# A change to a kernel

A Trainium2 kernel in raw Bass. Each change is traced through the code before it is run; then its result is given, and at the end why.

## The inputs

From the reference program:

~~~python
D_MODEL = 1024
BATCH = 1
SEQ = 1024
DEPTH = 2
DEC_BATCH = 1
DEC_SEQ = 32
PAST_LEN = 1024
CHUNK = 64
HEAD_DIM = 64
A_HEADS = 8
A_KV = 2
A_GROUP = A_HEADS // A_KV
IDX_HEADS = 4
IDX_DIM = 64
IDX_SCALE = (IDX_DIM ** -0.5) * (IDX_HEADS ** -0.5)
TOPK_MAX = 256
Q_BLOCK = 128
B_HEADS = 4
B_KV = 1
B_GROUP = B_HEADS // B_KV
WINDOW = 128
WIN_CHUNKS = WINDOW // CHUNK
M_HEADS = 4
N_MEM = 256
ROPE_THETA = 10000.0
EPS = 1e-6
A_W = A_HEADS * HEAD_DIM
B_W = B_HEADS * HEAD_DIM
M_W = M_HEADS * HEAD_DIM
MIX_W = A_W + B_W + M_W
IN_WIDTHS = (A_W, A_KV * HEAD_DIM, A_KV * HEAD_DIM, IDX_HEADS * IDX_DIM, IDX_DIM, IDX_HEADS,
             B_W, B_KV * HEAD_DIM, B_KV * HEAD_DIM, M_W, MIX_W)
IN_W = sum(IN_WIDTHS)
kernel_name = "hybrid_stream_dsa_swa_sink_mem_step"
_drawn_inputs = setup_inputs
def setup_inputs(seed: int = 0) -> dict:
    key = jax.random.key(seed)
    ks = jax.random.split(key, 18)
    f32 = jnp.float32
    nrm = lambda k, shape, scale: (jax.random.normal(k, shape, f32) * scale).astype(f32)
    return {
        "x_prompt": nrm(ks[0], (BATCH, SEQ, D_MODEL), 1.0),
        "x_sample": nrm(ks[1], (DEC_BATCH, DEC_SEQ, D_MODEL), 1.0),
        "mem_prompt": nrm(ks[2], (BATCH, N_MEM, D_MODEL), 1.0),
        "cache_a_k": nrm(ks[3], (DEPTH, DEC_BATCH, PAST_LEN, A_KV, HEAD_DIM), 1.0),
        "cache_a_v": nrm(ks[4], (DEPTH, DEC_BATCH, PAST_LEN, A_KV, HEAD_DIM), 1.0),
        "cache_idx_k": nrm(ks[5], (DEPTH, DEC_BATCH, PAST_LEN, IDX_DIM), 1.0),
        "cache_swa_k": nrm(ks[6], (DEPTH, DEC_BATCH, WINDOW, B_KV, HEAD_DIM), 1.0),
        "cache_swa_v": nrm(ks[7], (DEPTH, DEC_BATCH, WINDOW, B_KV, HEAD_DIM), 1.0),
        "cache_mem_k": nrm(ks[8], (DEPTH, DEC_BATCH, N_MEM, M_HEADS, HEAD_DIM), 1.0),
        "cache_mem_v": nrm(ks[9], (DEPTH, DEC_BATCH, N_MEM, M_HEADS, HEAD_DIM), 1.0),
        "g_norm": 1.0 + nrm(ks[10], (DEPTH, D_MODEL), 0.01),
        "w_in": nrm(ks[11], (DEPTH, D_MODEL, IN_W), D_MODEL ** -0.5),
        "sink": nrm(ks[12], (DEPTH, B_HEADS), 0.5),
        "g_mem": 1.0 + nrm(ks[13], (DEPTH, D_MODEL), 0.01),
        "w_mem_kv": nrm(ks[14], (DEPTH, D_MODEL, 2 * M_W), D_MODEL ** -0.5),
        "w_out": nrm(ks[15], (DEPTH, MIX_W, D_MODEL), MIX_W ** -0.5),
        "g_final": 1.0 + nrm(ks[16], (D_MODEL,), 0.01),
    }
def setup_inputs(seed=0):
    import zlib
    import numpy as np
    out = dict(_drawn_inputs(seed))
    spreads = {}
    factors = {'g_norm': 5.248, 'sink': 8.0, 'g_mem': 5.55, 'g_final': 5.716}
    for name, (base, spread) in spreads.items():
        noise = np.random.default_rng([zlib.crc32(name.encode()), seed]).standard_normal(out[name].shape)
        drawn = base * np.exp(spread * noise) if base else spread * noise
        out[name] = __import__('jax').numpy.asarray(drawn.astype(out[name].dtype))
    for name, factor in factors.items():
        out[name] = (out[name] * factor).astype(out[name].dtype)
    return out
~~~

## The kernel

This version passes the check below. Parts that the changes do not touch are left out, as marked.

~~~python
from contextlib import ExitStack
import concourse.bass as bass
from concourse import mybir
ALU = mybir.AluOpType
ACT = mybir.ActivationFunctionType
F32 = mybir.dt.float32
BF16 = mybir.dt.bfloat16
U32 = mybir.dt.uint32
I32 = mybir.dt.int32
AX_X = mybir.AxisListType.X
P = 128
D_MODEL = 1024
KD = D_MODEL // P
SEQ, DEC, PAST, N_MEM, DEPTH = 1024, 32, 1024, 256, 2
CHUNK, HD = 64, 64
NT = SEQ // P
SMP = NT
TILES = NT + 1
NTOK = SEQ + DEC
ROWS = [P] * NT + [DEC]
A_HEADS, A_KV, IDX_HEADS, B_HEADS, M_HEADS = 8, 2, 4, 4, 4
TOPK = min(256, SEQ // 4)
assert TOPK == min(256, (PAST + DEC) // 4)
SM_SCALE = HD ** -0.5
IDX_SCALE = HD ** -0.5 * IDX_HEADS ** -0.5
EPS = 1e-6
NEG = -3.0e38
C_AQ, C_AK, C_AV, C_IQ, C_IK, C_IW, C_BQ, C_BK, C_BV, C_MQ, C_GATE, C_END = (
    0, 512, 640, 768, 1024, 1088, 1092, 1348, 1412, 1476, 1732, 2756)
R_IQ, R_AK, R_IK, R_BQ, R_BK, R_END = 0, 256, 384, 512, 768, 896
NKEYS = [P * (t + 1) for t in range(NT)] + [PAST + DEC]
KEY_OFF = [sum(NKEYS[:t]) for t in range(TILES + 1)]
SEARCHED = [t for t in range(TILES) if NKEYS[t] > TOPK]
NS = len(SEARCHED)
SLOT = [0, 2, 1, 3]
NORMS = TILES + N_MEM // P
BY_ACT = SEARCHED[-3:]
SEARCH_STEPS = 32
CACHE_GROUPS = 6
def item_list():
    return [(t, kind, g) for t in range(TILES) for kind, g in [("B", 0), ("M", 0), ("A", 0), ("A", 1)]]
def keys_of(item):
    t, kind, _ = item
    return NKEYS[t] if kind == "A" else N_MEM if kind == "M" else P if t == 0 else 2 * P if t < SMP else P + DEC
def groups_of(item):
    n = keys_of(item)
    blocks = [(b, min(P, n - b * P)) for b in range(-(-n // P))]
    if item[1] == "M":
        return [[(h, b, w) for h in pair for b, w in blocks] for pair in ((0, 1), (2, 3))]
    return [[(h, b, w) for h in (0, 2, 1, 3)] for b, w in blocks]
def reads_scores(item):
    return item[1] == "M" or (item[1] == "B" and item[0] == SMP)
def score_steps(i):
    return [("QK", i, j) for j in range(4 if ITEMS[i][1] == "A" else 1)]
def attention_steps():
    steps, late = [], None
    def finish(late):
        i, g = late[1:]
        t, kind, kv = ITEMS[i]
        out = [late]
        if g == len(groups_of(ITEMS[i])) - 1:
            if kind == "M":
                out.append(("MIX", t, 1))
            elif (kind, kv) == ("A", 1):
                out.append(("MIX", t, 0))
            elif kind == "B" and t:
                out.append(("OUT", t - 1))
        return out
    for q in score_steps(0):
        steps += [q, ("SCALE",) + q[1:]]
    for i, it in enumerate(ITEMS):
        held = ITEMS[i + 1:i + 2] == [(SMP, "A", 0)]
        nxt = score_steps(i + 1) if i + 1 < len(ITEMS) and not held else []
        groups, given = len(groups_of(it)), 0
        for g in range(groups):
# ... lines 76 to 89 left out
                steps += [q, ("SCALE",) + q[1:]]
    return steps + finish(late) + [("OUT", SMP)]
def plan():
    steps = [("NORM", 0), ("NORM", 1)]
    for t in range(TILES):
        steps.append(("KEYS", t))
        if t + 2 < NORMS:
            steps.append(("NORM", t + 2))
        if t:
            steps.append(("KEYS_T", t - 1))
    steps += [("KEYS_T", SMP)] + [("CACHE", c) for c in range(CACHE_GROUPS)]
    steps += [("MEM", 0), ("MEM", 1), ("MEM_T", 0), ("MEM_T", 1)]
    steps += [("INDEX", t, h) for t in SEARCHED for h in range(IDX_HEADS)]
    steps.append(("TOPK",))
    for t in range(TILES):
        steps += [("QUERIES", t)] + [("COUNT",)] * 2
        if t:
            steps.append(("QUERIES_T", t - 1))
    steps.append(("QUERIES_T", SMP))
    for f in range(KD + 1):
        steps += [("GATE", f)] + [("COUNT",)] * min(3, SEARCH_STEPS - steps.count(("COUNT",)))
    assert steps.count(("COUNT",)) == SEARCH_STEPS
    return steps + attention_steps()
def kv_dmas(b, before):
    return sum(5 if t >= NT - 1 else 3 for t in range(b, before, 2))
def numbered(steps):
    score, turn, att = {}, {}, {}
    u = g = a = 0
# ... lines 118 to 129 left out
ITEMS = item_list()
STEPS = plan()
SCORE_USE, TURN_USE, ATT_GROUP = numbered(STEPS)
QK_STEPS = [s[1:] for s in STEPS if s[0] == "QK"]
SCALE_STEPS = [s[1:] for s in STEPS if s[0] == "SCALE"]
def norm_rows(n):
    return ROWS[n] if n < TILES else P
def turn_use(step, q=0):
    return TURN_USE[step + (("q", q),)]
def hybrid_stream_kernel(nc, x_prompt, x_sample, mem_prompt, cache_a_k, cache_a_v, cache_idx_k,
# ... lines 140 to 143 left out
    with ExitStack() as ctx:
        def sb(name, shape, dt=F32):
            return ctx.enter_context(nc.sbuf_tensor(name, shape, dt))
        first_sem = []
        def sem(name):
            s = ctx.enter_context(nc.semaphore(name))
            first_sem.append(s)
            return s
        score_ps = [ctx.enter_context(nc.psum_tensor(f"score_ps{b}", [P, 1024], F32)) for b in range(2)]
        turn_ps = [ctx.enter_context(nc.psum_tensor(f"turn_ps{b}", [P, 4, P], F32)) for b in range(2)]
        out_a_ps = ctx.enter_context(nc.psum_tensor("out_a_ps", [P, 4, P], F32))
        out_bm_ps = ctx.enter_context(nc.psum_tensor("out_bm_ps", [P, 4, P], F32))
# ... lines 156 to 159 left out
        one = sb("one", [P, 1])
# ... lines 161 to 184 left out
        bias = sb("bias", [P, KEY_OFF[TILES]])
# ... lines 186 to 191 left out
        work = sb("work", [P, 7744])
# ... lines 193 to 197 left out
        raw_turned = work[:, 2112:2112 + R_END]
        query_raw = [work[:, 2112 + 768 * b:2880 + 768 * b] for b in range(2)]
        query_turned = work[:, 5696:6208]
        cache_k_sb = work[:, 3648:4672].rearrange("p (b n) -> p b n", b=NT)
        cache_i_sb = work[:, 4672:5696].rearrange("p (b n) -> p b n", b=NT)
        cache_w_sb = work[:, 5696:5824]
        cache_m_sb = work[:, 5824:6336].rearrange("p (b n) -> p b n", b=2)
# ... lines 205 to 210 left out
        top = [sb(f"top{b}", [P, 8]) for b in range(2)]
        neg_top = [sb(f"neg_top{b}", [P, 4]) for b in range(2)]
        found, bit, trial, flips, kept = (sb(n, [P, NS], U32) for n in ("found", "bit", "trial", "flips", "kept"))
        count, need = (sb(n, [P, NS]) for n in ("count", "need"))
        start_dma = sem("start_dma")
        start_made = sem("start_made")
        rope_loaded = sem("rope_loaded")
# ... lines 218 to 238 left out
        iw_done = sem("iw_done")
        score_added = sem("score_added")
        extra_free = sem("extra_free")
        mask_done = sem("mask_done")
        query_roped = sem("query_roped")
        gate_stored = [sem(f"gate_stored{b}") for b in range(2)]
        neg_top_done = sem("neg_top_done")
# ... lines 246 to 255 left out
        class Order:
            def __init__(self, eng, s):
                self.eng, self.sem, self.n = eng, s, 0
            def link(self, ins):
                self.n += 1
                ins.then_inc(self.sem, 1)
                self.eng.wait_ge(self.sem, self.n)
            def mark(self, ins):
                self.n += 1
                ins.then_inc(self.sem, 1)
                return self.n
        def scores_made(eng, step):
            eng.wait_ge(score_full, SCORE_USE[step] + 1)
        def scores_taken(eng, step):
            u = SCORE_USE[step]
            eng.wait_ge(score_free[u % 2], u // 2 + 1)
        def turn_made(eng, step, q=0):
            eng.wait_ge(turn_full, turn_use(step, q) + 1)
        def turn_taken(eng, step, q=0):
            g = turn_use(step, q)
            eng.wait_ge(turn_free[g % 2], g // 2 + 1)
        def probs_written(eng, i, j):
            if reads_scores(ITEMS[i]):
                scores_taken(eng, ("QK", i, j))
            else:
                before = QK_STEPS[:QK_STEPS.index((i, j)) + 1]
                eng.wait_ge(prob_done, sum(not reads_scores(ITEMS[n]) for n, _ in before))
        def probs_turned(eng, i):
            turn_made(eng, ("PT", i, len(groups_of(ITEMS[i])) - 1))
        def sum_cols(i, j):
            kind, g = ITEMS[i][1:]
            return slice(4 * g + j, 4 * g + j + 1) if kind == "A" else slice(8, 12) if kind == "B" else slice(12, 16)
        def x_rows(t):
            return x_dram[t * P:t * P + ROWS[t], :]
        def rope_rows(ops, eng, x, w, heads, r, t, seq, before, done):
            half = HD // 2
            def table(c0, c1):
                return rope_sb[0:r, t:t + 1, c0:c1].broadcast_to([r, heads, c1 - c0])
# ... lines 294 to 298 left out
            eng.wait_ge(seq, before + 2)
            ops.tensor_tensor(x, x, table(0, HD), ALU.mult).then_inc(seq, 1)
            eng.wait_ge(seq, before + 3)
            ops.tensor_tensor(x, x, w, ALU.add).then_inc(done, 1)
        with nc.Block() as block:
            @block.sync
            def _(sp):
                sp.dma_start(x_dram[0:SEQ, :], x_prompt[0]).then_inc(start_dma, 16)
                sp.dma_start(x_dram[SEQ:NTOK, :], x_sample[0]).then_inc(start_dma, 16)
                sp.dma_start(rope_sb[:, 0:NT, :], rope_table[0:SEQ, :].rearrange("(t p) c -> p t c", p=P)
                             ).then_inc(rope_loaded, 16)
                sp.dma_start(rope_sb[0:DEC, SMP, :], rope_table[SEQ:NTOK, :]).then_inc(rope_loaded, 16)
                sp.wait_ge(start_dma, 32)
                sp.wait_ge(rope_loaded, 32)
            @block.gpsimd
            def _(pool):
                nc.gpsimd.memset(ident[:, :], 0.0).then_inc(start_made, 1)
                nc.gpsimd.memset(half_neg[:, :], -0.5)
                nc.gpsimd.memset(one[:, :], 1.0)
                nc.gpsimd.memset(iw[:, :, :], 0.0)
                nc.gpsimd.memset(sumsq[:, :], 1.0)
                nc.gpsimd.memset(count[:, :], 0.0)
                nc.gpsimd.memset(window_mask[:, :], 0.0).then_inc(start_made, 1)
                pool.wait_ge(start_made, 2)
                nc.gpsimd.affine_select(out=ident[:, :], in_=ident[:, :], compare_op=ALU.not_equal, fill=1.0,
                                        base=0, pattern=[[-1, P]], channel_multiplier=1).then_inc(start_made, 1)
                pool.wait_ge(start_made, 3)
                nc.gpsimd.memset(window_mask[0:CHUNK, 2 * P - CHUNK:], NEG).then_inc(start_made, 1)
                pool.wait_ge(start_made, 4)
                nc.gpsimd.memset(window_mask[CHUNK:P, 0:CHUNK], NEG).then_inc(start_made, 1)
                pool.wait_ge(start_made, 5)
        with nc.Fori(0, DEPTH) as layer:
            with nc.Block() as block:
                @block.sync
                def _(sp):
                    def w_cols(slot, c0, c1):
                        sp.dma_start(w_slot[slot][:, :, 0:c1 - c0],
                                     w_in[layer, :, c0:c1].rearrange("(k p) n -> p k n", p=P)
                                     ).then_inc(w_loaded[slot], 16)
                    def x_load(n):
                        if n >= 2:
                            turn_made(sp, ("NORM", n - 2), 1)
                        src = x_rows(n) if n < TILES else mem_prompt[0, (n - TILES) * P:(n - TILES + 1) * P, :]
                        sp.dma_start(x_sb[n % 2][0:norm_rows(n), :], src).then_inc(x_loaded[n % 2], 16)
                    with nc.allow_non_contiguous_dma("per-feature scales, one per partition"):
                        sp.dma_start(gamma[:, 0, :], g_norm[layer].rearrange("(k p) -> p k", p=P)
# ... lines 345 to 420 left out
                    def tile_load(t):
                        if t < 2:
                            for b in range(2):
                                sp.wait_ge(gate_stored[b], 16 * len(range(b, KD + 1, 2)))
                        else:
                            sp.wait_ge(x_stored[t % 2], 16 * (t // 2))
                            sp.wait_ge(mixed_a, t - 1)
                        sp.dma_start(x_sb[t % 2][0:ROWS[t], :], x_rows(t)).then_inc(x_loaded[t % 2], 16)
                        sp.dma_start(gate_sb[t % 2][:, :, 0:ROWS[t]],
                                     gate_dram[:, :, t * P:t * P + ROWS[t]].rearrange("f p n -> p f n")
                                     ).then_inc(gate_loaded[t % 2], 16)
# ... lines 432 to 442 left out
                def _(pe):
                    def score_buffer(step):
                        u = SCORE_USE[step]
                        if u >= 2:
                            pe.wait_ge(score_free[u % 2], u // 2)
                        return score_ps[u % 2]
                    def turn(step, q, blocks):
                        g = turn_use(step, q)
                        if g >= 2:
                            pe.wait_ge(turn_free[g % 2], g // 2)
                        for i, src in enumerate(blocks):
                            r, c = src.shape[0], src.shape[1]
                            last = nc.tensor.transpose(turn_ps[g % 2][0:c, i, 0:r], src, ident[0:r, 0:r])
                        last.then_inc(turn_full, 1)
                    def project(out, cols, lhs, w, done=None):
                        for k in range(KD):
                            last = nc.tensor.matmul(out[:, 0:cols], lhs(k), w[:, k, 0:cols],
                                                    start=(k == 0), stop=(k == KD - 1))
                        return last
                    for step in STEPS:
# ... lines 463 to 504 left out
                        elif kind == "GATE":
                            f = step[1]
                            for b in range(2):
                                pe.wait_ge(w_loaded[b], 16 * 3)
                            out = score_buffer(step)
                            for c in range(2) if f < KD else range(KD):
# ... lines 511 to 516 left out
                        elif kind == "KEYS_T":
                            t = step[1]
                            pe.wait_ge(rope_done, t + 1)
                            part = [raw[t % 2][0:ROWS[t], P * j:P * (j + 1)] for j in range(7)]
                            turn(step, 0, part[0:4])
                            turn(step, 1, part[4:7])
                        elif kind == "INDEX":
                            t, h = step[1:]
                            if step == ("INDEX", SEARCHED[0], 0):
                                turn_taken(pe, ("KEYS_T", SMP), 0)
                                for c in range(4):
                                    turn_taken(pe, ("CACHE", CACHE_GROUPS - 1 - c))
                            r, half, k0 = ROWS[t], HD * (h % 2), 0 if t < SMP else SEQ
                            out = score_buffer(step)
                            q = iqT[half:half + HD, h // 2, t * P:t * P + r]
                            for c in range(0, NKEYS[t], 512):
# ... lines 533 to 535 left out
                                else:
                                    if h:
                                        pe.wait_ge(extra_free, h)
                                    o = out_bm_ps[0:r, 0, 0:w]
                                last = nc.tensor.matmul(o, q, ikT[half:half + HD, k0 + c:k0 + c + w],
                                                        start=True, stop=True)
                            last.then_inc(score_full, 1)
                        elif kind == "QUERIES_T":
                            t = step[1]
                            pe.wait_ge(query_roped, t + 1)
                            part = [query_raw[t % 2][0:ROWS[t], P * j:P * (j + 1)] for j in range(6)]
                            turn(step, 0, part[0:4])
# ... lines 548 to 626 left out
                        elif kind == "OUT":
                            t = step[1]
                            r = ROWS[t]
                            pe.wait_ge(mixed_bm, t + 1)
                            pe.wait_ge(mixed_a, t + 1)
                            out = score_buffer(step)
                            pe.wait_ge(w_out_loaded, 32)
                            for c in range(2):
                                last = project(out[0:r, 512 * c:512 * (c + 1)], 512,
# ... lines 636 to 638 left out
                def _(act):
                    def scores(step):
                        u = SCORE_USE[step]
                        act.wait_ge(score_full, u + 1)
                        return score_ps[u % 2], score_free[u % 2]
                    def turned(step, q=0):
                        g = turn_use(step, q)
                        act.wait_ge(turn_full, g + 1)
                        return turn_ps[g % 2], turn_free[g % 2]
                    for step in STEPS:
                        kind = step[0]
                        if kind == "NORM":
                            n = step[1]
                            r = norm_rows(n)
                            act.wait_ge(x_loaded[n % 2], 16 * (n // 2 + 1))
                            if n:
                                act.wait_ge(square_done, n)
                            nc.scalar.activation(square_out[0:r, :], x_sb[n % 2][0:r, :], ACT.Square,
                                                 accum_out=sumsq[0:r, n:n + 1]).then_inc(square_done, 1)
                        elif kind == "CACHE":
                            c = step[1]
# ... lines 660 to 689 left out
                            def put(dst, c0, c1):
                                c0, c1 = (c0 - C_AK, c1 - C_AK) if c1 <= C_IK else (c0 + second, c1 + second)
                                return nc.scalar.copy(dst, ps[0:r, c0:c1])
# ... lines 693 to 777 left out
                        elif kind == "PT" and turn_use(step) % 2:
# ... lines 779 to 781 left out
                            if a >= 3:
                                act.wait_ge(pv_done, a - 2)
                            nc.scalar.copy(prob_t[a % 3][0:w, :, 0:r], bank[0:w, :, 0:r]).then_inc(free, 1)
                @block.gpsimd
                def _(pool):
                    for step in STEPS:
                        kind = step[0]
                        if kind == "NORM":
                            n = step[1]
                            r = norm_rows(n)
                            pool.wait_ge(square_done, n + 1)
                            nc.gpsimd.tensor_scalar(meansq[0:r, n:n + 1], sumsq[0:r, n:n + 1], 1.0 / D_MODEL, EPS,
                                                    ALU.mult, ALU.add).then_inc(mean_done, 1)
                            pool.wait_ge(mean_done, n + 1)
                            nc.gpsimd.tensor_tensor(rstd[0:r, n:n + 1], meansq[0:r, n:n + 1], half_neg[0:r, 0:1],
                                                    ALU.pow).then_inc(rstd_done, 1)
                        elif kind == "QUERIES":
                            t = step[1]
                            r = ROWS[t]
                            scores_taken(pool, ("QUERIES", t))
                            q = query_raw[t % 2][0:r, 0:512].rearrange("p (h d) -> p h d", d=HD)
                            w = query_turned[0:r, :].rearrange("p (h d) -> p h d", d=HD)
                            rope_rows(nc.gpsimd, pool, q, w, A_HEADS, r, t, pool_seq, 3 * t, query_roped)
                @block.vector
                def _(dve):
                    order = Order(dve, dve_seq)
                    link = order.link
                    def signal(ins, s, value):
                        ins.then_inc(s, 1)
                        dve.wait_ge(s, value)
                    def scores(step):
                        u = SCORE_USE[step]
                        dve.wait_ge(score_full, u + 1)
                        return score_ps[u % 2], score_free[u % 2]
                    def turned(step, q=0):
                        g = turn_use(step, q)
                        dve.wait_ge(turn_full, g + 1)
                        return turn_ps[g % 2], turn_free[g % 2]
                    def scored(i):
                        t = SEARCHED[i]
                        return bias[0:ROWS[t], KEY_OFF[t]:KEY_OFF[t + 1]]
                    def as_float(bits):
                        link(nc.vector.tensor_scalar(flips[:, :].bitcast(I32), bits.bitcast(I32), 31, -1,
                                                     ALU.arith_shift_right, ALU.bitwise_xor))
                        link(nc.vector.tensor_scalar(flips[:, :].bitcast(I32), flips[:, :].bitcast(I32), -2 ** 31, None,
                                                     ALU.bitwise_or))
                        link(nc.vector.tensor_tensor(flips[:, :], flips[:, :], bits, ALU.bitwise_xor))
                    def top_k():
                        link(nc.vector.memset(found[:, :], 0))
                        link(nc.vector.memset(bit[:, :], 1 << 31))
                        base = order.n
                        per_step = 3 + 1 + NS + 3
                        with dve.Fori(0, 32) as i:
                            search_step(i, base, per_step)
                        order.n = base + 32 * per_step
                        as_float(found[:, :])
                        value = flips[:, :].bitcast(F32)
                        for i, t in enumerate(SEARCHED):
                            link(nc.vector.tensor_scalar(tie_a[0:ROWS[t], 0:NKEYS[t]], scored(i),
                                                         value[0:ROWS[t], i:i + 1], None, ALU.is_gt, ALU.add,
                                                         accum_out=count[0:ROWS[t], i:i + 1]))
                        link(nc.vector.tensor_scalar(need[:, :], count[:, :], -1.0, float(TOPK), ALU.mult, ALU.add))
                        for i, t in enumerate(SEARCHED):
                            r, n = ROWS[t], NKEYS[t]
                            x, v = scored(i), value[0:r, i:i + 1]
                            equal, rank = tie_a[0:r, 0:n], tie_b[0:r, 0:n]
                            link(nc.vector.tensor_scalar(equal, x, v, None, ALU.is_equal))
                            link(nc.vector.tensor_tensor_scan(rank, one[0:r, 0:1].broadcast_to([r, n]), equal, 0.0,
                                                              ALU.mult, ALU.add))
                            link(nc.vector.scalar_tensor_tensor(out=equal, in0=rank, scalar=need[0:r, i:i + 1], in1=equal,
                                                                op0=ALU.is_le, op1=ALU.mult))
                            link(nc.vector.scalar_tensor_tensor(out=equal, in0=x, scalar=v, in1=equal,
                                                                op0=ALU.is_gt, op1=ALU.add))
                            ins = nc.vector.tensor_scalar(x, equal, 1.0, -NEG, ALU.subtract, ALU.mult)
                            link(ins)
                    def search_step(i, base, per_step):
                        seq = [0]
                        def linked(ins):
                            seq[0] += 1
                            ins.then_inc(dve_seq, 1)
                            dve.wait_ge(dve_seq, i * per_step + (base + seq[0]))
                        linked(nc.vector.tensor_tensor(trial[:, :], found[:, :], bit[:, :], ALU.bitwise_or))
                        linked(nc.vector.tensor_scalar(flips[:, :].bitcast(I32), trial[:, :].bitcast(I32), 31, -1,
                                                       ALU.arith_shift_right, ALU.bitwise_xor))
                        linked(nc.vector.tensor_scalar(flips[:, :].bitcast(I32), flips[:, :].bitcast(I32), -2 ** 31, None,
                                                       ALU.bitwise_or))
                        linked(nc.vector.tensor_tensor(flips[:, :], flips[:, :], trial[:, :], ALU.bitwise_xor))
                        value = flips[:, :].bitcast(F32)
                        for c, t in enumerate(SEARCHED):
                            linked(nc.vector.tensor_scalar(tie_a[0:ROWS[t], 0:NKEYS[t]], scored(c),
                                                           value[0:ROWS[t], c:c + 1], None, ALU.is_ge, ALU.add,
                                                           accum_out=count[0:ROWS[t], c:c + 1]))
                        linked(nc.vector.scalar_tensor_tensor(out=kept[:, :], in0=count[:, :], scalar=TOPK - 0.5,
                                                              in1=bit[:, :], op0=ALU.is_ge, op1=ALU.mult))
                        linked(nc.vector.tensor_tensor(found[:, :], found[:, :], kept[:, :], ALU.bitwise_or))
                        linked(nc.vector.tensor_scalar(bit[:, :], bit[:, :], 1, None, ALU.logical_shift_right))
                        assert seq[0] == per_step
                    tie_a, tie_b = relu_sb
                    for step in STEPS:
                        kind = step[0]
                        if kind == "NORM":
                            n = step[1]
                            r = norm_rows(n)
                            dve.wait_ge(rstd_done, n + 1)
                            nc.vector.tensor_scalar(x_sb[n % 2][0:r, :], x_sb[n % 2][0:r, :], rstd[0:r, n:n + 1], None,
                                                    ALU.mult).then_inc(x_normed, 1)
                            if n == 0:
                                dve.wait_ge(params_loaded, 16 * (2 + B_HEADS))
                            for q in range(2):
                                bank, free = turned(step, q)
                                dst = (hT_v[:, 4 * q:4 * q + 4, n * P:n * P + r] if n < TILES else
                                       memhT[:, 4 * q:4 * q + 4, (n - TILES) * P:(n - TILES + 1) * P])
                                g = gamma[:, int(n >= TILES), 4 * q:4 * q + 4].rearrange("p (k a) -> p k a", a=1)
                                nc.vector.tensor_tensor(dst, bank[:, :, 0:r], g.broadcast_to([P, 4, r]), ALU.mult
                                                        ).then_inc(free, 1)
                        elif kind == "KEYS":
                            t = step[1]
                            r = ROWS[t]
                            scores_taken(dve, ("KEYS", t))
# ... lines 901 to 920 left out
                        elif kind == "INDEX":
# ... lines 922 to 924 left out
                            if n > 1024:
                                dve.wait_ge(extra_free, h + 1)
                            else:
                                scores_taken(dve, step)
# ... lines 929 to 942 left out
                                    link(nc.vector.memset(s, 0.0))
                                    link(nc.vector.memset(s[0:CHUNK, NKEYS[t] - CHUNK:], NEG))
                            top_k()
                        elif kind == "QK":
                            i, j = step[1:]
                            t, what, g = ITEMS[i]
                            r, b = ROWS[t], i % 2
# ... lines 950 to 953 left out
                            if what == "A":
# ... lines 955 to 966 left out
                                nc.vector.tensor_scalar(neg_b[0:r, j:j + 1], top_b[0:r, j:j + 1], -SM_SCALE, None,
                                                        ALU.mult).then_inc(neg_top_done, 1)
                                continue
                            w = keys_of(ITEMS[i])
# ... lines 971 to 1042 left out
            def _(sp):
                sp.dma_start(g_final_sb, g_final.rearrange("(a n) -> a n", a=1).broadcast_to([P, D_MODEL])
                             ).then_inc(params_loaded, 16)
                for t in range(TILES + 1):
                    if t < TILES:
                        if t >= 2:
                            sp.wait_ge(x_stored[t % 2], 16 * (t // 2))
                        sp.dma_start(x_sb[t % 2][0:ROWS[t], :], x_rows(t)).then_inc(x_loaded[t % 2], 16)
                    if t:
                        n = t - 1
                        sp.wait_ge(x_added, n + 1)
                        dst = y_prompt[0, n * P:(n + 1) * P, :] if n < SMP else y_sample[0]
                        sp.dma_start(dst, x_sb[n % 2][0:ROWS[n], :]).then_inc(x_stored[n % 2], 16)
                for b in range(2):
                    sp.wait_ge(x_stored[b], 16 * len(range(b, TILES, 2)))
            @block.scalar
            def _(act):
                for t in range(TILES):
                    r = ROWS[t]
                    act.wait_ge(x_loaded[t % 2], 16 * (t // 2 + 1))
                    if t:
                        act.wait_ge(square_done, t)
                    nc.scalar.activation(square_out[0:r, :], x_sb[t % 2][0:r, :], ACT.Square,
                                         accum_out=sumsq[0:r, t:t + 1]).then_inc(square_done, 1)
            @block.gpsimd
            def _(pool):
                for t in range(TILES):
                    r = ROWS[t]
                    pool.wait_ge(square_done, t + 1)
                    nc.gpsimd.tensor_scalar(meansq[0:r, t:t + 1], sumsq[0:r, t:t + 1], 1.0 / D_MODEL, EPS,
                                            ALU.mult, ALU.add).then_inc(mean_done, 1)
                    pool.wait_ge(mean_done, t + 1)
                    nc.gpsimd.tensor_tensor(rstd[0:r, t:t + 1], meansq[0:r, t:t + 1], half_neg[0:r, 0:1],
                                            ALU.pow).then_inc(rstd_done, 1)
            @block.vector
            def _(dve):
                dve.wait_ge(params_loaded, 16)
                for t in range(TILES):
                    r = ROWS[t]
                    dve.wait_ge(rstd_done, t + 1)
                    nc.vector.scalar_tensor_tensor(out=x_sb[t % 2][0:r, :], in0=x_sb[t % 2][0:r, :],
                                                   scalar=rstd[0:r, t:t + 1], in1=g_final_sb[0:r, :],
                                                   op0=ALU.mult, op1=ALU.mult).then_inc(x_added, 1)
_INS = ["x_prompt", "x_sample", "mem_prompt", "cache_a_k", "cache_a_v", "cache_idx_k", "cache_swa_k", "cache_swa_v",
        "cache_mem_k", "cache_mem_v", "g_norm", "w_in", "sink", "g_mem", "w_mem_kv", "w_out", "g_final"]
_OUTS = [(1, SEQ, D_MODEL), (1, DEC, D_MODEL), (DEPTH, 1, SEQ, 2, 64), (DEPTH, 1, SEQ, 2, 64), (DEPTH, 1, SEQ, 64),
# ... lines 1089 to 1091 left out
def rope_constants():
    import numpy as np
    half = HD // 2
    freq = np.float32(10000.0) ** (-np.arange(half, dtype=np.float32) / np.float32(half))
    pos = np.concatenate([np.arange(SEQ), PAST + np.arange(DEC)]).astype(np.float32)
    ang = pos[:, None] * freq[None, :]
    c, s = np.cos(ang), np.sin(ang)
    return np.concatenate([c, c, -s, s], axis=1).astype(np.float32)
def kernel(**inputs):
# ... lines 1101 to 1106 left out
    for name in _INS:
        a = _np.ascontiguousarray(inputs[name])
        arrays[f"in_{name}_dram"] = a
        args.append(nc.dram_tensor(f"in_{name}_dram", a.shape, _mybir.dt.from_np(a.dtype), kind="ExternalInput").ap())
    table = rope_constants()
    arrays["rope_table_dram"] = table
    args.append(nc.dram_tensor("rope_table_dram", table.shape, F32, kind="ExternalInput").ap())
    args.append(nc.dram_tensor("x_scratch", (NTOK, D_MODEL), F32, kind="Internal").ap())
    args.append(nc.dram_tensor("gate_scratch", (KD, P, NTOK), F32, kind="Internal").ap())
    for i, shape in enumerate(_OUTS):
        args.append(nc.dram_tensor(f"out_{i}_dram", shape, F32, kind="ExternalOutput").ap())
# ... lines 1118 to 1121 left out
~~~

## The check

Each version is built for the chip and then run in the instruction-level simulator with its race detector on. The run must end, and the outputs must be finite and agree with the reference within bounds. A version can fail by a data race, a semaphore race, a deadlock, NaN or inf, wrong values, a read of memory that it has not written, or a refusal by the build. The simulator fills memory that was never written with NaN and refuses most reads of bytes that still belong to an earlier tile. The race detector takes semaphore waits and drains, with what follows from them, as order. Queue order serves between TensorE's matmuls and transposes, except in the row-tile case below; on another engine it does not order a compute instruction's write after an earlier compute instruction's read, whatever the distance. It also counts as data races, when nothing orders them, two engines on one PSUM bank and 32-partition quadrant, reads included; two matmuls from different row tiles of one tiling mode into one bank and quadrant; and two Pool instructions in which different Q7 cores both read or both write the same 16 partitions, the cores being counted from each operand's start partition. A wait on an engine's compute instruction covers its earlier compute instructions. Most reads of SBUF or PSUM bytes last written under another tensor's name are refused, padding included.

## Change 1, to the kernel above

~~~diff
--- before.py
+++ after.py
@@ -69,6 +69,8 @@
     for q in score_steps(0):
         steps += [q, ("SCALE",) + q[1:]]
     for i, it in enumerate(ITEMS):
+        if it[1] == "B" and it[0] in SEARCHED:
+            steps.append(("MASK", SEARCHED.index(it[0])))
         held = ITEMS[i + 1:i + 2] == [(SMP, "A", 0)]
         nxt = score_steps(i + 1) if i + 1 < len(ITEMS) and not held else []
         groups, given = len(groups_of(it)), 0
@@ -90,19 +92,18 @@
                 steps += [q, ("SCALE",) + q[1:]]
     return steps + finish(late) + [("OUT", SMP)]
 def plan():
-    steps = [("NORM", 0), ("NORM", 1)]
+    steps = [("SQUARE", 0), ("SQUARE", 1), ("NORM", 0), ("NORM", 1)]
     for t in range(TILES):
-        steps.append(("KEYS", t))
-        if t + 2 < NORMS:
-            steps.append(("NORM", t + 2))
+        steps += [("SQUARE", t + 2), ("KEYS", t), ("NORM", t + 2)]
         if t:
             steps.append(("KEYS_T", t - 1))
-    steps += [("KEYS_T", SMP)] + [("CACHE", c) for c in range(CACHE_GROUPS)]
-    steps += [("MEM", 0), ("MEM", 1), ("MEM_T", 0), ("MEM_T", 1)]
+        steps.append(("ROPE", t))
+    steps += [("CACHE", c) for c in range(CACHE_GROUPS)]
+    steps += [("MEM", 0), ("MEM", 1), ("MEM_T", 0), ("MEM_T", 1), ("KEYS_T", SMP)]
     steps += [("INDEX", t, h) for t in SEARCHED for h in range(IDX_HEADS)]
     steps.append(("TOPK",))
     for t in range(TILES):
-        steps += [("QUERIES", t)] + [("COUNT",)] * 2
+        steps += [("QUERIES", t)] + [("COUNT",)] * 3
         if t:
             steps.append(("QUERIES_T", t - 1))
     steps.append(("QUERIES_T", SMP))
@@ -198,6 +199,7 @@
         raw_turned = work[:, 2112:2112 + R_END]
         query_raw = [work[:, 2112 + 768 * b:2880 + 768 * b] for b in range(2)]
         query_turned = work[:, 5696:6208]
+        signs = [work[:, 3648 + 528 * c:4176 + 528 * c].bitcast(BF16) for c in range(len(BY_ACT))]
         cache_k_sb = work[:, 3648:4672].rearrange("p (b n) -> p b n", b=NT)
         cache_i_sb = work[:, 4672:5696].rearrange("p (b n) -> p b n", b=NT)
         cache_w_sb = work[:, 5696:5824]
@@ -211,7 +213,8 @@
         top = [sb(f"top{b}", [P, 8]) for b in range(2)]
         neg_top = [sb(f"neg_top{b}", [P, 4]) for b in range(2)]
         found, bit, trial, flips, kept = (sb(n, [P, NS], U32) for n in ("found", "bit", "trial", "flips", "kept"))
-        count, need = (sb(n, [P, NS]) for n in ("count", "need"))
+        count, quota, margin, least, need = (sb(n, [P, NS]) for n in ("count", "quota", "margin", "least", "need"))
+        neg_trial = sb("neg_trial", [P, NS])
         start_dma = sem("start_dma")
         start_made = sem("start_made")
         rope_loaded = sem("rope_loaded")
@@ -239,7 +242,8 @@
         iw_done = sem("iw_done")
         score_added = sem("score_added")
         extra_free = sem("extra_free")
-        mask_done = sem("mask_done")
+        trial_ready = sem("trial_ready")
+        act_counted = sem("act_counted")
         query_roped = sem("query_roped")
         gate_stored = [sem(f"gate_stored{b}") for b in range(2)]
         neg_top_done = sem("neg_top_done")
@@ -318,6 +322,8 @@
                 nc.gpsimd.memset(iw[:, :, :], 0.0)
                 nc.gpsimd.memset(sumsq[:, :], 1.0)
                 nc.gpsimd.memset(count[:, :], 0.0)
+                for i, t in enumerate(SEARCHED):
+                    nc.gpsimd.memset(quota[:, i:i + 1], float(2 * TOPK - NKEYS[t]) if t in BY_ACT else float(TOPK))
                 nc.gpsimd.memset(window_mask[:, :], 0.0).then_inc(start_made, 1)
                 pool.wait_ge(start_made, 2)
                 nc.gpsimd.affine_select(out=ident[:, :], in_=ident[:, :], compare_op=ALU.not_equal, fill=1.0,
@@ -523,9 +529,8 @@
                         elif kind == "INDEX":
                             t, h = step[1:]
                             if step == ("INDEX", SEARCHED[0], 0):
-                                turn_taken(pe, ("KEYS_T", SMP), 0)
-                                for c in range(4):
-                                    turn_taken(pe, ("CACHE", CACHE_GROUPS - 1 - c))
+                                for b in range(2):
+                                    turn_taken(pe, ("KEYS_T", SMP), b)
                             r, half, k0 = ROWS[t], HD * (h % 2), 0 if t < SMP else SEQ
                             out = score_buffer(step)
                             q = iqT[half:half + HD, h // 2, t * P:t * P + r]
@@ -645,9 +650,19 @@
                         g = turn_use(step, q)
                         act.wait_ge(turn_full, g + 1)
                         return turn_ps[g % 2], turn_free[g % 2]
+                    counted = 0
                     for step in STEPS:
                         kind = step[0]
-                        if kind == "NORM":
+                        if kind == "COUNT":
+                            counted += 1
+                            act.wait_ge(trial_ready, counted)
+                            for c, t in enumerate(BY_ACT):
+                                r, i = ROWS[t], SEARCHED.index(t)
+                                ins = nc.scalar.activation(signs[c][0:r, 0:NKEYS[t]], bias[0:r, KEY_OFF[t]:KEY_OFF[t + 1]],
+                                                           ACT.Sign, bias=neg_trial[0:r, i:i + 1],
+                                                           accum_out=count[0:r, i:i + 1])
+                            ins.then_inc(act_counted, 1)
+                        elif kind == "SQUARE":
                             n = step[1]
                             r = norm_rows(n)
                             act.wait_ge(x_loaded[n % 2], 16 * (n // 2 + 1))
@@ -786,7 +801,7 @@
                 def _(pool):
                     for step in STEPS:
                         kind = step[0]
-                        if kind == "NORM":
+                        if kind == "SQUARE":
                             n = step[1]
                             r = norm_rows(n)
                             pool.wait_ge(square_done, n + 1)
@@ -827,33 +842,47 @@
                                                      ALU.bitwise_or))
                         link(nc.vector.tensor_tensor(flips[:, :], flips[:, :], bits, ALU.bitwise_xor))
                     def top_k():
+                        link(nc.vector.memset(least[:, :], 0.0))
                         link(nc.vector.memset(found[:, :], 0))
                         link(nc.vector.memset(bit[:, :], 1 << 31))
                         base = order.n
-                        per_step = 3 + 1 + NS + 3
-                        with dve.Fori(0, 32) as i:
+                        per_step = 4 + NS - len(BY_ACT) + 4
+                        with dve.Fori(0, SEARCH_STEPS) as i:
                             search_step(i, base, per_step)
-                        order.n = base + 32 * per_step
+                        order.n = base + SEARCH_STEPS * per_step
                         as_float(found[:, :])
                         value = flips[:, :].bitcast(F32)
-                        for i, t in enumerate(SEARCHED):
-                            link(nc.vector.tensor_scalar(tie_a[0:ROWS[t], 0:NKEYS[t]], scored(i),
-                                                         value[0:ROWS[t], i:i + 1], None, ALU.is_gt, ALU.add,
-                                                         accum_out=count[0:ROWS[t], i:i + 1]))
-                        link(nc.vector.tensor_scalar(need[:, :], count[:, :], -1.0, float(TOPK), ALU.mult, ALU.add))
-                        for i, t in enumerate(SEARCHED):
-                            r, n = ROWS[t], NKEYS[t]
-                            x, v = scored(i), value[0:r, i:i + 1]
-                            equal, rank = tie_a[0:r, 0:n], tie_b[0:r, 0:n]
-                            link(nc.vector.tensor_scalar(equal, x, v, None, ALU.is_equal))
-                            link(nc.vector.tensor_tensor_scan(rank, one[0:r, 0:1].broadcast_to([r, n]), equal, 0.0,
-                                                              ALU.mult, ALU.add))
-                            link(nc.vector.scalar_tensor_tensor(out=equal, in0=rank, scalar=need[0:r, i:i + 1], in1=equal,
-                                                                op0=ALU.is_le, op1=ALU.mult))
-                            link(nc.vector.scalar_tensor_tensor(out=equal, in0=x, scalar=v, in1=equal,
-                                                                op0=ALU.is_gt, op1=ALU.add))
-                            ins = nc.vector.tensor_scalar(x, equal, 1.0, -NEG, ALU.subtract, ALU.mult)
-                            link(ins)
+                        first = NS - len(BY_ACT)
+                        for i in range(first, NS):
+                            r, n = ROWS[SEARCHED[i]], NKEYS[SEARCHED[i]]
+                            link(nc.vector.tensor_scalar(tie_a[0:r, 0:n], scored(i), value[0:r, i:i + 1], None, ALU.is_gt,
+                                                         ALU.add, accum_out=count[0:r, i:i + 1]))
+                            link(nc.vector.tensor_scalar(tie_a[0:r, 0:n], scored(i), value[0:r, i:i + 1], 3.4e38,
+                                                         ALU.is_le, ALU.mult))
+                            link(nc.vector.tensor_tensor_reduce(tie_b[0:r, 0:n], tie_a[0:r, 0:n], scored(i), 1.0, 3.4e38,
+                                                                ALU.add, ALU.min, least[0:r, i:i + 1]))
+                        c = slice(first, NS)
+                        link(nc.vector.tensor_scalar(margin[:, c], count[:, c], float(TOPK), None, ALU.is_ge))
+                        link(nc.vector.tensor_tensor(least[:, c], least[:, c], margin[:, c], ALU.mult))
+                        link(nc.vector.tensor_scalar(margin[:, c], margin[:, c], -1.0, 1.0, ALU.mult, ALU.add))
+                        link(nc.vector.tensor_tensor(value[:, c], value[:, c], margin[:, c], ALU.mult))
+                        link(nc.vector.tensor_tensor(value[:, c], value[:, c], least[:, c], ALU.add))
+                    def mask_tile(i):
+                        r, n = ROWS[SEARCHED[i]], NKEYS[SEARCHED[i]]
+                        x, v = scored(i), flips[0:r, i:i + 1].bitcast(F32)
+                        equal, rank = tie_a[0:r, 0:n], tie_b[0:r, 0:n]
+                        link(nc.vector.tensor_scalar(rank, x, v, None, ALU.is_gt, ALU.add,
+                                                     accum_out=count[0:r, i:i + 1]))
+                        link(nc.vector.tensor_scalar(need[0:r, i:i + 1], count[0:r, i:i + 1], -1.0, float(TOPK),
+                                                     ALU.mult, ALU.add))
+                        link(nc.vector.tensor_scalar(equal, x, v, None, ALU.is_equal))
+                        link(nc.vector.tensor_tensor_scan(rank, one[0:r, 0:1].broadcast_to([r, n]), equal, 0.0,
+                                                          ALU.mult, ALU.add))
+                        link(nc.vector.scalar_tensor_tensor(out=equal, in0=rank, scalar=need[0:r, i:i + 1], in1=equal,
+                                                            op0=ALU.is_le, op1=ALU.mult))
+                        link(nc.vector.scalar_tensor_tensor(out=equal, in0=x, scalar=v, in1=equal,
+                                                            op0=ALU.is_gt, op1=ALU.add))
+                        link(nc.vector.tensor_scalar(x, equal, 1.0, -NEG, ALU.subtract, ALU.mult))
                     def search_step(i, base, per_step):
                         seq = [0]
                         def linked(ins):
@@ -867,11 +896,15 @@
                                                        ALU.bitwise_or))
                         linked(nc.vector.tensor_tensor(flips[:, :], flips[:, :], trial[:, :], ALU.bitwise_xor))
                         value = flips[:, :].bitcast(F32)
+                        nc.vector.tensor_scalar(neg_trial[:, :], value, -1.0, None, ALU.mult).then_inc(trial_ready, 1)
                         for c, t in enumerate(SEARCHED):
-                            linked(nc.vector.tensor_scalar(tie_a[0:ROWS[t], 0:NKEYS[t]], scored(c),
-                                                           value[0:ROWS[t], c:c + 1], None, ALU.is_ge, ALU.add,
-                                                           accum_out=count[0:ROWS[t], c:c + 1]))
-                        linked(nc.vector.scalar_tensor_tensor(out=kept[:, :], in0=count[:, :], scalar=TOPK - 0.5,
+                            if t not in BY_ACT:
+                                linked(nc.vector.tensor_scalar(tie_a[0:ROWS[t], 0:NKEYS[t]], scored(c),
+                                                               value[0:ROWS[t], c:c + 1], None, ALU.is_ge, ALU.add,
+                                                               accum_out=count[0:ROWS[t], c:c + 1]))
+                        dve.wait_ge(act_counted, i + 1)
+                        linked(nc.vector.tensor_tensor(margin[:, :], count[:, :], quota[:, :], ALU.subtract))
+                        linked(nc.vector.scalar_tensor_tensor(out=kept[:, :], in0=margin[:, :], scalar=-0.25,
                                                               in1=bit[:, :], op0=ALU.is_ge, op1=ALU.mult))
                         linked(nc.vector.tensor_tensor(found[:, :], found[:, :], kept[:, :], ALU.bitwise_or))
                         linked(nc.vector.tensor_scalar(bit[:, :], bit[:, :], 1, None, ALU.logical_shift_right))
@@ -879,12 +912,15 @@
                     tie_a, tie_b = relu_sb
                     for step in STEPS:
                         kind = step[0]
-                        if kind == "NORM":
+                        if kind == "SQUARE":
                             n = step[1]
                             r = norm_rows(n)
                             dve.wait_ge(rstd_done, n + 1)
                             nc.vector.tensor_scalar(x_sb[n % 2][0:r, :], x_sb[n % 2][0:r, :], rstd[0:r, n:n + 1], None,
                                                     ALU.mult).then_inc(x_normed, 1)
+                        elif kind == "NORM":
+                            n = step[1]
+                            r = norm_rows(n)
                             if n == 0:
                                 dve.wait_ge(params_loaded, 16 * (2 + B_HEADS))
                             for q in range(2):
@@ -894,7 +930,7 @@
                                 g = gamma[:, int(n >= TILES), 4 * q:4 * q + 4].rearrange("p (k a) -> p k a", a=1)
                                 nc.vector.tensor_tensor(dst, bank[:, :, 0:r], g.broadcast_to([P, 4, r]), ALU.mult
                                                         ).then_inc(free, 1)
-                        elif kind == "KEYS":
+                        elif kind == "ROPE":
                             t = step[1]
                             r = ROWS[t]
                             scores_taken(dve, ("KEYS", t))
@@ -943,6 +979,8 @@
                                     link(nc.vector.memset(s, 0.0))
                                     link(nc.vector.memset(s[0:CHUNK, NKEYS[t] - CHUNK:], NEG))
                             top_k()
+                        elif kind == "MASK":
+                            mask_tile(step[1])
                         elif kind == "QK":
                             i, j = step[1:]
                             t, what, g = ITEMS[i]
~~~

### Trace

1. Hunks in order.
- `attention_steps`: a `("MASK", index)` step before each searched tile's B item.
- `plan`: NORM split into SQUARE and NORM, KEYS into KEYS and ROPE; `("KEYS_T", SMP)` moved behind MEM_T; three COUNTs per QUERIES.
- `signs`: three bf16 views of `work`, from column 3648.
- New tensors `quota`, `margin`, `least`, `neg_trial`; semaphore `mask_done` replaced by `trial_ready` and `act_counted`.
- Pool memsets `quota`.
- PE: the wait before the first INDEX is rewritten.
- ACT: a COUNT branch with Sign and `accum_out`; its NORM branch is renamed SQUARE, and so is Pool's.
- DVE: search counts shared with ACT, a repair with `least`, masks moved to `mask_tile`, NORM branch split, KEYS branch renamed ROPE.

2. Step counts. `NORMS` is 9 + 2 = 11. SQUARE and NORM run 0, 1, then t + 2 for t = 0..8, so up to 10: every index once. COUNT: 9 x 3 = 27; GATE 0 adds min(3, 5) = 3, GATE 1 adds min(3, 2) = 2, later ones add min(3, 0) = 0. The total of 32 meets the assertion. The numbering of turns and score uses in `numbered` is partly left out; its branches cannot be checked against the new kinds.

3. Can the split norm loop deadlock? DVE runs SQUARE 0, 1, NORM 0, 1, SQUARE 2, NORM 2, ROPE 0, SQUARE 3. SQUARE 2 needs x row block 2, whose load waits `turn_made(sp, ("NORM", 0), 1)`. PE reaches NORM 0 after `x_normed` 1, and its banks are freed by DVE's NORM 0, which stands ahead of SQUARE 2. In a middle trip, SQUARE 6 needs NORM 4's turns, which stand two trips earlier on PE. The last, SQUARE 10, needs NORM 8. No cycle appears.

4. ROPE against KEYS_T. PE's `KEYS_T` t waits `pe.wait_ge(rope_done, t + 1)`. In trip 1 the order is SQUARE 3, KEYS 1, NORM 3, KEYS_T 0, ROPE 1; ROPE 0 was in trip 0. ROPE 8 ends trip 8, and `KEYS_T` 8 follows MEM_T. ROPE 8 needs ACT's KEYS 8, earlier on ACT. Whether a MEM evacuation touches `raw[0]` before the late KEYS_T is in left-out lines, so nothing is concluded there.

5. Does the shortened INDEX wait lose an order? The last turns before INDEX are now `KEYS_T` SMP, q = 0 and 1. Consecutive turns use opposite banks, and `turn_taken` waits for the full count of `turn_free[g % 2]`. Each earlier turn of that bank had to be freed before PE could reuse it. Two waits therefore cover CACHE and MEM_T as well as the keys.

6. Search handshake, DVE. `SEARCHED` is 2..8, NS = 7, `BY_ACT` = [6, 7, 8]. Linked instructions: 4 for the trial and its float form, 4 counts, then margin, kept, found, bit: 12. `per_step = 4 + NS - len(BY_ACT) + 4` = 12. `neg_trial` increments only `trial_ready`, hence is not counted. The assertion holds, and `order.n` advances by 32 x 12.

7. Handshake, waits. Trip i: `trial_ready` reaches i + 1; ACT's `counted` is i + 1; ACT runs three Signs, the last increments `act_counted`; DVE waits `dve.wait_ge(act_counted, i + 1)`. Could trip i + 1 overwrite `neg_trial` while ACT reads? DVE has waited for the third Sign, and a wait on an engine's compute instruction covers its earlier compute instructions. Could ACT rewrite `count` while `margin` reads it? The margin instruction is linked before the next trial. Within a trip DVE and ACT write different columns of `count`. The clears between layers are not printed; both names come from `sem`, which enters them in `first_sem`.

8. Does ACT block on something that DVE does after TOPK? Between COUNTs ACT meets QUERIES, QUERIES_T and GATE. Query rope is on Pool, in the printed lines. Who evacuates QUERIES_T is left out; DVE already sat in `top_k` through that stretch, but ACT did not depend on it. No printed line closes a cycle.

9. Space and aliasing of `signs`. Each view is 528 fp32 columns, or 1056 bf16: enough for 1056 keys. They cover 3648..5232. `query_raw` is 2112..3648 and `query_turned` 5696..6208: disjoint. `cache_k_sb` and `cache_i_sb` are overlapped, but PE finished those transposes before INDEX, and DVE reached its first `trial_ready` through INDEX's scores. Signs is only a discard output. The sums -1, 0, 1 accumulate in `count`, which is F32, so bf16 loses nothing. The Trainium skill states that the accumulator output adds the fp32 results along the free dimension.

10. Are the values right? Sign sums give greater minus less. With no ties, count >= 256 becomes sum >= 512 - n, which is `2 * TOPK - NKEYS[t]`: -384, -512, -544. Suppose the trial equals the 256th value: greater 255, equal 1, sum 511 - n, margin -1, below -0.25, so not kept. The search then ends one float below. The repair counts `is_gt` at that value, finds at least 256, and takes `least`, the minimum above, which is the 256th value. With two equal at the edge, greater 255 gives margin 0 and is kept, the later count is 255, and `value` stays. Both cases agree with the reference threshold. The additive mask 3.4e38 plus a score <= value stays finite.

11. Rows 32..127 of column 6. ACT writes `count` there only on 32 rows; the rest hold Pool's 0.0. Margin is 0 + 544, always kept, so `found` fills with ones. At the ninth trip the trial is 0xFF800000, whose float is +inf, and later ones are NaN patterns; `neg_trial[:, :]` takes them on all 128 partitions, and the repair carries them in `value[:, c]`. Do they reach a result? Sign reads `neg_trial[0:r, ...]`, and `mask_tile` reads `flips[0:r, ...]`, with r = 32. They stay in dead rows. If the check refuses any nonfinite intermediate, this is the place; no printed line shows that it reaches an output.

12. Unwritten reads. `least` is set to 0.0 over all rows before use; `quota` is set column by column for all 7; `margin` is written whole before it is read; `need` is written per tile before its scalar use. `flips`, which `mask_tile` reads late, is changed only inside `top_k`.

13. `mask_tile` in attention. It writes `tie_a` and `tie_b`, the `relu_sb` pair, later than before. Whether an attention buffer shares those bytes is in left-out lines. The mask of tile t stands before its B item, and the A items' QK steps come only later, so `bias` is masked before it is read. Each instruction is linked on `dve_seq`, and ACT's reads of `bias` ended at `act_counted` 32.

14. Operands. A `[r, 1]` fp32 bias for ACTIVATE is legal; Pool writes only SBUF. The search writes `count`, `margin` and `neg_trial` in fp32, and the bf16 output is merely a discard of Sign.

15. Weighing. The riskiest new access is `neg_trial` with `count` across two engines, closed by `dve.wait_ge(act_counted, i + 1)`. Open risks are the nonfinite dead rows of step 11, then the late use of `relu_sb` and the late KEYS_T in unseen lines. Arithmetic, handshake and step order close, so a pass is the forecast.

Verdict before the run: it passes the check (chance of passing: 66 in 100).

### Result

The version produced NaN or inf.

~~~text
NonfiniteError: flips has 96 nonfinite elements, 10.714285714285714%
~~~

## Trying a fix

Step 11 found this: the message's 96 elements of `flips`, 10.714 % of 128 x 7, are rows 32..127 of column 6. Quota changes cannot help, since never keeping also ends in NaN patterns. Float reads in `neg_trial` and the repair must stop at each tile's rows.

~~~diff
--- before.py
+++ after.py
@@ -862,10 +862,11 @@
                             link(nc.vector.tensor_tensor_reduce(tie_b[0:r, 0:n], tie_a[0:r, 0:n], scored(i), 1.0, 3.4e38,
                                                                 ALU.add, ALU.min, least[0:r, i:i + 1]))
-                        c = slice(first, NS)
-                        link(nc.vector.tensor_scalar(margin[:, c], count[:, c], float(TOPK), None, ALU.is_ge))
-                        link(nc.vector.tensor_tensor(least[:, c], least[:, c], margin[:, c], ALU.mult))
-                        link(nc.vector.tensor_scalar(margin[:, c], margin[:, c], -1.0, 1.0, ALU.mult, ALU.add))
-                        link(nc.vector.tensor_tensor(value[:, c], value[:, c], margin[:, c], ALU.mult))
-                        link(nc.vector.tensor_tensor(value[:, c], value[:, c], least[:, c], ALU.add))
+                        for i in range(first, NS):
+                            p, c = slice(0, ROWS[SEARCHED[i]]), slice(i, i + 1)
+                            link(nc.vector.tensor_scalar(margin[p, c], count[p, c], float(TOPK), None, ALU.is_ge))
+                            link(nc.vector.tensor_tensor(least[p, c], least[p, c], margin[p, c], ALU.mult))
+                            link(nc.vector.tensor_scalar(margin[p, c], margin[p, c], -1.0, 1.0, ALU.mult, ALU.add))
+                            link(nc.vector.tensor_tensor(value[p, c], value[p, c], margin[p, c], ALU.mult))
+                            link(nc.vector.tensor_tensor(value[p, c], value[p, c], least[p, c], ALU.add))
                     def mask_tile(i):
                         r, n = ROWS[SEARCHED[i]], NKEYS[SEARCHED[i]]
@@ -897,5 +898,9 @@
                         linked(nc.vector.tensor_tensor(flips[:, :], flips[:, :], trial[:, :], ALU.bitwise_xor))
                         value = flips[:, :].bitcast(F32)
-                        nc.vector.tensor_scalar(neg_trial[:, :], value, -1.0, None, ALU.mult).then_inc(trial_ready, 1)
+                        for c in range(NS - len(BY_ACT), NS):
+                            r = ROWS[SEARCHED[c]]
+                            ins = nc.vector.tensor_scalar(neg_trial[0:r, c:c + 1], value[0:r, c:c + 1], -1.0, None,
+                                                          ALU.mult)
+                        ins.then_inc(trial_ready, 1)
                         for c, t in enumerate(SEARCHED):
                             if t not in BY_ACT:
~~~

Every float read of `flips` now stops at `ROWS`, and ACT reads only the `neg_trial` columns and rows that are written. The third of the new instructions increments `trial_ready` and covers the two before it; `per_step` stays 12. The repair adds ten linked instructions, counted by `order.n` outside the loop. Hidden risks remain in unseen lines: the late use of `relu_sb` by `mask_tile`, the late `KEYS_T` and the operand form of `tensor_tensor_reduce`. A pass is more likely than not. Chance of passing: 77 in 100.

The patched version passed the check.

The run confirms that the row-limited float accesses of `flips` pass the check, though the patched version was not run on a chip. No run tested either hunk alone. The patch cures the refused reads and keeps all of ACT's tiles. It changes no live value that is read later, and the nonfinite bit patterns stay in the dead rows of `flips`: it removes the float reads that the check refuses. It gives up the whole-tile forms: one `neg_trial` instruction per trip becomes three, and five repair instructions become fifteen. Splitting off column 6 alone, with columns 4 and 5 at full height, would be another place.

## Why change 1 failed

The deciding rule comes from the check and its message: no NaN or inf may be read as a float by a DVE instruction on the way, even in rows that reach no output. Before the change, `value[0:ROWS[t], c:c + 1]` kept float reads to live rows.

Only the checker objects: Sign and `mask_tile` read `0:r`, and the Trainium skill states that Vector lanes are independent per partition. No chip run is shown.

The trace in hindsight. Step 11 had the fault but played it down by asking "Do they reach a result?" and answering, truly, that "They stay in dead rows". It left open whether the check refuses a nonfinite intermediate, although the check lists NaN or inf as a failure of its own beside the demand for finite outputs. Step 15 ranked this certain event as an open risk beside possible ones.

A comparison with the earlier kernel would have weighed it. There `found` stays 0 in the dead rows, and late trials such as 0x00400000 already become NaN patterns in `flips`, yet no float read touches them. The new `neg_trial` instruction was the first float read of every row. So the nonfinite bits were old and the full-height read was new, which is why the patched version changes the reads and leaves `quota` alone.

The remaining counts recheck: 32 COUNT steps, 12 linked instructions per trip, views ending at 5232, and the tie arithmetic of step 10.

To carry over. When a change adds a whole-tile float read of a bit-built tensor, work out its values in the rows of a partial tile that nothing counts; under a check that refuses nonfinite intermediates, dead rows decide the result.
